# A change to a kernel

A Trainium2 kernel in raw Bass. Each change is traced through the code before it is run; then its result is given, and at the end why.

## The inputs

From the reference program:

~~~python
D_MODEL = 1024
BATCH = 1
SEQ = 128
DEPTH = 2
DEC_BATCH = 1
DEC_SEQ = 512
PAST_LEN = 128
GRID_W = 64
N_BRANCH = 4
BRANCH_W = 256
CONV_W = 3
GQA_HEADS = 4
GQA_KV_HEADS = 2
GQA_GROUP = GQA_HEADS // GQA_KV_HEADS
GQA_HEAD_DIM = 64
RET_HEADS = 4
RET_KEY_DIM = 64
RET_VAL_DIM = 64
RET_CHUNK = 128
DIFF_HEADS = 4
DIFF_HEAD_DIM = 32
Q_BLOCK = 128
ROPE_THETA = 10000.0
EPS = 1e-6
GQA_Q_W = GQA_HEADS * GQA_HEAD_DIM
GQA_KV_W = GQA_KV_HEADS * GQA_HEAD_DIM
RET_QK_W = RET_HEADS * RET_KEY_DIM
RET_V_W = RET_HEADS * RET_VAL_DIM
DIFF_QK_W = DIFF_HEADS * 2 * DIFF_HEAD_DIM
DIFF_V_W = DIFF_HEADS * 2 * DIFF_HEAD_DIM
IN_WIDTHS = (
    BRANCH_W, BRANCH_W, BRANCH_W, BRANCH_W,
    GQA_Q_W, GQA_KV_W, GQA_KV_W, BRANCH_W,
    RET_QK_W, RET_QK_W, RET_V_W, BRANCH_W,
    DIFF_QK_W, DIFF_QK_W, DIFF_V_W, BRANCH_W,
)
IN_W = sum(IN_WIDTHS)
kernel_name = "hybrid_prefix_diffusion_step"
~~~

The reference program's inputs, by name, type and shape:

~~~text
x_prompt: float32 [1, 128, 1024]
x_sample: float32 [1, 512, 1024]
cache_gqa_k: float32 [1, 2, 128, 2, 64]
cache_gqa_v: float32 [1, 2, 128, 2, 64]
cache_diff_k: float32 [1, 2, 128, 4, 2, 32]
cache_diff_v: float32 [1, 2, 128, 4, 64]
state_ret: float32 [1, 2, 2, 4, 64, 64]
c: float32 [1, 1024]
c_ctx: float32 [1024]
w_ada: float32 [2, 1024, 3072]
b_ada: float32 [2, 3072]
norm_gain: float32 [2, 1024]
w_in: float32 [2, 1024, 3840]
conv_w: float32 [2, 3, 256]
gqa_q_gain: float32 [2, 64]
gqa_k_gain: float32 [2, 64]
ret_decay: float32 [2, 2, 4]
diff_lambda: float32 [2, 4, 32]
diff_norm_gain: float32 [2, 64]
w_branch: float32 [2, 4, 256, 1024]
w_mgate: float32 [2, 1024, 4096]
w_out: float32 [2, 1024, 1024]
final_gain: float32 [1024]
~~~

## The kernel

This version passes the check below. Parts that the changes do not touch are left out, as marked.

~~~python
import math
from contextlib import ExitStack
import concourse.bass as bass
import concourse.mybir as mybir
from concourse.alu_op_type import AluOpType as ALU
ACT = mybir.ActivationFunctionType
AX = mybir.AxisListType
F32 = mybir.dt.float32
F32R = mybir.dt.float32r
P = 128
DM = 1024
KT = DM // P
DEPTH = 2
NT = 5
TOK = NT * P
HALF = TOK // 2
GRID_W = 64
RAW = 2
EARLY = 6
EARLY_SLOTS = [2, 3, 4, 5, 1]
CW = 256
WARM_ADA, WARM_TURN = 1, 2
WK = KT + 2
EPS = 1e-6
KEYS = 5 * P
CTX_KEYS = 5
O_SCALE = 2.0 ** -30
LAMBDA_INIT = [0.8 - 0.6 * math.exp(-0.3 * l) for l in range(DEPTH)]
A_BG, A_CG, A_IN, A_GATE = 0, 256, 512, 768
B_Q, B_KV, B_GATE = 1024, 1280, 1536
C_Q, C_K, C_V, C_GATE = 1792, 2048, 2304, 2560
D_Q, D_K, D_V, D_GATE = 2816, 3072, 3328, 3584
R_GAIN, R_BADA, R_CONV, R_CTX, R_C, R_END = 0, 16, 64, 76, 84, 92
C_ID, C_ONE, C_RF, C_GF, C_RB, C_GB, C_POS, C_HALF, C_END = 0, 128, 256, 384, 512, 640, 768, 772, 780
ROPE_B, ROPE_D = 4 * 2 * 64, 4 * 2 * 32
class Step:
    def __init__(self, kind, l=0, br="", t=0, h=0, n=0, kt=0, what="", part=0, comps=(), src="", col=0, branch=None,
                 c=0, blk=0, half=0, j=0, pi=0, dest="", b=0, k=0, q=0, of=None):
        self.of = of
        self.kind, self.l, self.br, self.t, self.h, self.n, self.kt = kind, l, br, t, h, n, kt
        self.what, self.part, self.comps, self.src, self.col, self.branch = what, part, comps, src, col, branch
        self.c, self.blk, self.half, self.j, self.pi, self.dest, self.b, self.k, self.q = c, blk, half, j, pi, dest, b, k, q
def spread(main, side):
    out, at = [], 0
    for i, m in enumerate(main):
        out += m
        upto = (i + 1) * len(side) // len(main)
        for s in side[at:upto]:
            out += s
        at = upto
    return out
def staged(rows):
    n = max(g for g, _, _ in rows) + 1
    out = [[] for _ in range(n)]
    for g, _, steps in sorted(rows, key=lambda r: (r[0], r[1])):
        out[g] += steps
    return out
def key_groups(l, br):
    rows = []
    for i, kt in enumerate([0, CTX_KEYS, 1, 2, 3, 4]):
        rows.append((i, 5, [Step("cat", l=l, br=br, what="k", kt=kt)]))
        rows.append((i + 1, 0, [Step("turn", l=l, br=br, what="k", kt=kt)]))
    return staged(rows)
def query_groups(l, br):
    rows = []
# ... lines 66 to 91 left out
                rows.append((e + 2, 3, [Step("oturn", l=l, br=br, t=t)]))
                rows.append((e + 3, 11, [Step("onorm", l=l, br=br, t=t, part=0)]))
                rows.append((e + 5, 11, [Step("onorm", l=l, br=br, t=t, part=1)]))
                rows.append((e + 7, 3, [Step("yturn", l=l, br=br, t=t)]))
    return staged(rows)
def retention_groups(l):
    rows = []
    for t in range(NT):
        rows.append((2 * t, 5, [Step("kdecay", l=l, t=t)]))
        rows.append((2 * t + 2, 0, [Step("delta", l=l, t=t)]))
    for i in range(3):
        rows.append((2 * NT + 2 + i, 9 * (i > 0), [Step("scan", l=l, part=i)]))
    g = 2 * NT
    for t in range(NT):
        rows.append((g, 6, [Step("qdecay", l=l, t=t)]))
        rows.append((g + 2, 3, [Step("rturn", l=l, t=t)]))
        rows.append((g + 4, 2, [Step("rscore", l=l, t=t)]))
        rows.append((g + 6, 1, [Step("rout", l=l, t=t)]))
        rows.append((g + 9, 0, [Step("oturn", l=l, br="C", t=t)]))
        rows.append((g + 9, 7, [Step("onorm", l=l, br="C", t=t, part=0)]))
        rows.append((g + 10, 8, [Step("onorm", l=l, br="C", t=t, part=1)]))
        rows.append((g + 12, 4, [Step("yturn", l=l, br="C", t=t)]))
        g += 4
    return staged(rows)
def make_plan():
    plan = []
    n_chunk = [0]
    def chunk(l, src, col, branch=None):
        c = Step("load", l=l, n=n_chunk[0], src=src, col=col, branch=branch)
        n_chunk[0] += 1
        return c
    def pieces(c):
        return [Step("split", l=c.l, n=c.n, part=i, of=c) for i in range(4 if c.branch is None else 5)]
# ... lines 125 to 128 left out
        def ysplits(br):
            return [Step("ysplit", l=l, br=br, half=h) for h in range(2)]
        def tok(src, col, dest):
            c = chunk(l, src, col)
            return c, [[Step("ztok", l=l, n=c.n, t=t, dest=dest)] for t in range(NT)]
# ... lines 134 to 148 left out
        def feat(col, dest):
            c = chunk(l, "w_in", col)
            return c, [[Step("zfeat", l=l, n=c.n, blk=b, half=h, dest=dest)] for b in range(2) for h in range(2)]
        def gates(i, pi, q):
            c = chunk(l, "w_mgate", i * DM + q * CW, branch=i)
            return c, [[Step("gate", l=l, n=c.n, blk=b, half=h),
                        Step("branch", l=l, n=c.n, blk=b, half=h, j=2 * q + b, pi=pi)]
                       for b in range(2) for h in range(2)]
# ... lines 157 to 168 left out
        def units(ch):
            out = []
            for c, us in ch:
                for k, u in enumerate(us):
                    out += [[("chunk", c, 2, 1)] * (k == 0) + [Step("pass", l=l, n=c.n, q=0, of=u[0])], [Step("pass", l=l, n=c.n, q=1, of=u[0])], u]
            return out
        def pair(two):
            (ck, _), (cq, _) = two
            k, q = units(two[:1]), units(two[1:])
            k[0][0], q[0] = ("chunk", ck, 1, 1), q[0][1:]
            q[9] = [("chunk", cq, 1, 1)] + q[9]
            kt, qt = ([sum(x[3 * t:3 * t + 3], []) for t in range(NT)] for x in (k, q))
            out = [kt[0]]
            for t in range(NT - 1):
                out += [kt[t + 1], qt[t]]
            return out + [qt[NT - 1]]
# ... lines 185 to 187 left out
            def quarter(j):
                return [Step("adat", l=0, c=4 + j, part=j % 2), *[Step("warm", part=WARM_TURN)] * (j == 2), Step("scales", l=0, part=j), Step("hquarter", l=0, part=j)]
# ... lines 190 to 317 left out
            due = [(at, s) for at, s in due if at > passes]
    assert not later and not due
    return number(out)
def number(plan):
    n = dict.fromkeys(("big", "big_act", "out", "bk", "tg", "tp", "hturn", "to", "sc", "maps", "exps", "rscore",
                       "adat", "adav", "adas", "pieces", "raw", "pow", "es", "head", "comb", "cat", "hstat", "ysplit", "msplit", "mod",
                       "square", "qturn", "kdecay", "qdecay", "ada", "asplit", "vec", "bkd", "kturn", "bturn"), 0)
    raw_total = [0] * EARLY
    chunk_used, first_piece = {}, {}
    pieces_of, es_turn, head_to, qslot_sc, last_big = {}, {}, {}, {}, {}
    raws, comb_of, v_tiles, z_tiles = {}, {}, {}, {}
    for s in plan:
        k = s.kind
        s.before = dict(n)
# ... lines 332 to 403 left out
        if k in ("turn", "pt", "hturn", "rturn") and not (k == "turn" and s.br == "B" and s.what == "q"):
            s.tp = n["tp"]
            s.tp_h = n["hturn"]
            s.tp_k = n["kturn"]
            n["tp"] += 1
            n["kturn"] += k == "turn" and s.what == "k"
        if k == "hturn":
            s.of = s
            n["hturn"] += 1
        if k in ("pv", "oturn", "yturn", "delta", "rout", "adat") or (k == "turn" and s.br == "B" and s.what == "q"):
            s.to = n["to"]
            n["to"] += 1
        if k in ("map", "rscore"):
# ... lines 417 to 478 left out
            if k in ("hstat", "vec"):
                n[k] += 1
        if k == "adat":
            s.rows_need = n["bkd"] - 1 + s.part
        if k in ("ysplit", "adat"):
            n[k] += 1
        if k in ("msplit", "kdecay", "qdecay", "square"):
            n[k] += 1
    o_last, fm_last = {}, 0
    outs = {(s.l, s.t): s.big + 1 for s in plan if s.kind == "out"}
    for s in plan:
        if s.kind == "square":
            s.of.squared = s.before["square"]
# ... lines 492 to 514 left out
def build(nc, t_in, t_out, x_mid, gate_rows):
    plan = make_plan()
    ctx = ExitStack()
    with ctx:
        def sb(name, shape, dt=F32):
            return ctx.enter_context(nc.sbuf_tensor(name, shape, dt))
        def bank(name, cols=512):
            return ctx.enter_context(nc.psum_tensor(name, [P, cols], F32))
        def sem(name):
            return ctx.enter_context(nc.semaphore(name))
# ... lines 525 to 530 left out
        za = sb("za", [P, NT, 512])
# ... lines 532 to 540 left out
        gy = sb("gy", [P, 2, TOK])
        tg = sb("tg", [P, 2, HALF])
        ra = sb("ra", [P, 512])
        rb = sb("rb", [P, 512])
        o_s = sb("o_s", [P, 2, 256])
        cst = sb("cst", [P, 256])
        small = sb("small", [P, C_END - C_HALF])
        mask = sb("mask", [P, DEPTH, 4, P])
        rope_b = sb("rope_b", [P, 4, 2, 64])
        rope_d = sb("rope_d", [P, 4, 2, 32])
        cols = sb("cols", [P, R_END])
        cond_w = sb("cond_w", [P, 2 * KT + 32])
        mod = sb("mod", [P, DEPTH, 24, 2])
        gs = sb("gs", [P, KT, 2])
        qk_gain = sb("qk_gain", [P, DEPTH, 2, 64])
        d_gain = sb("d_gain", [P, DEPTH, 64])
        neg_lam = sb("neg_lam", [P, DEPTH])
        lg = sb("lg", [P, DEPTH, 2, 4])
        dq = sb("dq", [P, DEPTH, 4, 2])
        dk = sb("dk", [P, DEPTH, 4, 2])
        cd = sb("cd", [P, DEPTH, 4])
        kc = sb("kc", [P, 256])
        st = sb("st", [P, 8])
        rs = sb("rs", [P, 8])
        ssum = sb("ssum", [P, NT])
# ... lines 566 to 568 left out
        e_sum = sb("e_sum", [P, 8])
        e_inv = sb("e_inv", [P, 2, 4, 2])
        ratio = sb("ratio", [P, 4])
        ident, ones = cst[:, 0:P], cst[:, P:2 * P]
        E, PT, CAT = 0, 4 * TOK, 6 * TOK
        catb = work[:, CAT:CAT + 1024]
        x_res = [za[:, 0:2, :].rearrange("p a b -> p (a b)"), za[:, 2:4, :].rearrange("p a b -> p (a b)"),
                 zv[:, 0:4, :].rearrange("p a b -> p (a b)"), work[:, E:E + 1024],
                 work[:, E + 1024:E + 2048]]
        gate_bc = work[:, PT:PT + 2048].rearrange("p (c n) -> p c n", c=2)
        final_gain = merged[:, 0:2, :].rearrange("p a b -> p (a b)")[:, 0:DM]
        mflat = merged[:, :, :].rearrange("p a b -> p (a b)")
        x_scaled = lambda l, t: mflat[:, (t % 2) * DM:(t % 2 + 1) * DM] if l else x_res[t]
        def raw_slot(i):
            return w_raw[:, i, 0:KT, :] if i < RAW else early_raw[:, i - RAW, :, :] if i < 5 else mflat[:, 0:KT * CW].rearrange("p (k n) -> p k n", k=KT)
        def ada_half(s):
            return raw_slot(s.slot).rearrange("p (a b) n -> p a (b n)", b=2)
        def raw_rows(s):
            a, b = s.rows
            return raw_slot(s.of.slot)[:, a:b, :] if b <= KT else w_raw[:, s.of.slot, a:b, :]
# ... lines 589 to 596 left out
        rel, pos = shape_c[:, 0:4 * P].rearrange("p (a n) -> p a n", a=4), shape_c[:, 4 * P:4 * P + 4]
        decay = work[:, PT + 5 * P:PT + 9 * P]
        neg_half = small[:, 0:8]
        rt = work[:, E:E + 1024].rearrange("p (k n) -> p k n", k=8)
# ... lines 601 to 604 left out
        G = [bank("G0"), bank("G1")]
        BK = bank("BK")
        S = bank("S", 1024)
        TP = bank("TP", 1024)
        TO = bank("TO")
        raw_in = [sem(f"raw_in{i}") for i in range(EARLY)]
        small_in = sem("small_in")
# ... lines 612 to 619 left out
        big_done, big_evac, out_evac = sem("big_done"), sem("big_evac"), sem("out_evac")
        bk_done, bk_evac, tg_used = sem("bk_done"), sem("bk_evac"), sem("tg_used")
        tp_done, tp_evac, h_half = sem("tp_done"), sem("tp_evac"), sem("h_half")
        to_done, to_evac = sem("to_done"), sem("to_evac")
# ... lines 624 to 628 left out
        hh_done, hl_done = sem("hh_done"), sem("hl_done")
        hq_act, hq_dve, hq_hi = sem("hq_act"), sem("hq_dve"), sem("hq_hi")
        y_ready, yh_done, yl_done = sem("y_ready"), sem("yh_done"), sem("yl_done")
        mh_done, ml_done = sem("mh_done"), sem("ml_done")
        onorm_done = sem("onorm_done")
        kdec_done, qdec_done, scan_done = sem("kdec_done"), sem("qdec_done"), sem("scan_done")
        gate_out, gate_in = sem("gate_out"), sem("gate_in")
        x_added, x_new, stored, cache_out = sem("x_added"), sem("x_new"), [sem(f"stored{t}") for t in range(NT)], sem("cache_out")
        y_stored = sem("y_stored")
        first_in = [sem(f"first_in{i}") for i in range(4)]
        dve_step, act_step = sem("dve_step"), sem("act_step")
        setup_act, setup_dve, setup_pe, mod_done = sem("setup_act"), sem("setup_dve"), sem("setup_pe"), sem("mod_done")
        vec_done = sem("vec_done")
# ... lines 642 to 655 left out
        def raw_chunk(s):
            return t_in[s.src][s.l][:, s.col:s.col + CW].rearrange("(k p) c -> p k c", p=P)
        block = ctx.enter_context(nc.Block())
        @block.sync
        def _(sp):
            sp.dma_start(table[R_CTX:R_C, :], t_in["c_ctx"].rearrange("(r c) -> r c", c=P)).then_inc(tables_in, 16)
            sp.dma_start(table[R_C:R_END, :], t_in["c"].rearrange("b (r c) -> (b r) c", c=P)).then_inc(tables_in, 16)
            sp.dma_start(cst[:, :], t_in["consts"][:, 0:256]).then_inc(tables_in, 16)
            sp.dma_start(table[R_GAIN:R_BADA, :], t_in["norm_gain"].rearrange("l (r c) -> (l r) c", c=P)).then_inc(tables_in, 16)
            sp.dma_start(table[R_BADA:R_CONV, :], t_in["b_ada"].rearrange("l (r c) -> (l r) c", c=P)).then_inc(tables_in, 16)
            sp.dma_start(table[R_CONV:R_CTX, :], t_in["conv_w"].rearrange("l k (r c) -> (l k r) c", c=P)).then_inc(tables_in, 16)
            sp.dma_start(small[:, :], t_in["consts"][:, C_HALF:C_END]).then_inc(small_in, 16)
            for s in plan:
                if s.kind in ("load", "asplit"):
                    if s.last and s.last.kind == "load":
                        sp.wait_ge(lo_done, s.last.last_piece)
                    elif s.last and s.last.q == 1:
                        sp.wait_ge(ada_used, s.last.a + 1)
                    elif s.last:
                        sp.wait_ge(ada_added, s.last.last_use)
                    if s.kind == "asplit":
                        sp.dma_start(ada_half(s), t_in["w_ada"][s.l][4 * P * s.half:4 * P * (s.half + 1), 512 * s.c:512 * s.c + 512]
                                     .rearrange("(k p) c -> p k c", p=P)).then_inc(raw_in[s.slot], 16)
                        continue
                    if s.kind == "load" and s.n == 0:
                        for i in range(4):
                            sp.dma_start(raw_slot(s.slot)[:, 2 * i:2 * i + 2, :], raw_chunk(s)[:, 2 * i:2 * i + 2, :]).then_inc(first_in[i], 16)
                        continue
                    sp.dma_start(raw_slot(s.slot), raw_chunk(s)).then_inc(raw_in[s.slot], 16)
                    if s.kind == "load" and s.branch is not None:
                        q = (s.col % DM)
                        sp.dma_start(w_raw[:, s.slot, KT:WK, :],
                                     t_in["w_branch"][s.l, s.branch][:, q:q + CW].rearrange("(k p) c -> p k c", p=P)
                                     ).then_inc(raw_in[s.slot], 16)
                if s.kind == "xfirst":
                    sp.dma_start(x_res[s.t], x_tile(0, s.t)).then_inc(x_in[s.t], 16)
                    if s.t == NT - 1:
                        sp.dma_start(shape_c, t_in["consts"][:, C_RF:C_HALF]).then_inc(consts_in, 16)
                        sp.dma_start(lg[:, :, :, :].rearrange("p l a h -> p (l a h)"),
                                      t_in["ret_decay"].rearrange("l a h -> (l a h)").partition_broadcast(P)).then_inc(params_in, 16)
                        sp.dma_start(rb[:, 0:256], t_in["diff_lambda"].rearrange("l a d -> (l a d)").partition_broadcast(P)).then_inc(params_in, 16)
                        sp.dma_start(qk_gain[:, :, 0, :], t_in["gqa_q_gain"].partition_broadcast(P)).then_inc(params_in, 16)
                        sp.dma_start(qk_gain[:, :, 1, :], t_in["gqa_k_gain"].partition_broadcast(P)).then_inc(params_in, 16)
                        sp.dma_start(d_gain[:, :, :], t_in["diff_norm_gain"].partition_broadcast(P)).then_inc(params_in, 16)
                        sp.dma_start(rope_b[:, :, :, :], t_in["rope_b"].rearrange("p (t a n) -> p t a n", t=4, a=2)).then_inc(consts_in, 16)
                        sp.dma_start(rope_d[:, :, :, :], t_in["rope_d"].rearrange("p (t a n) -> p t a n", t=4, a=2)).then_inc(consts_in, 16)
                if s.kind == "ynorm":
                    sp.wait_ge(x_new, 2 * s.t + s.part + 1)
                    half = slice(512 * s.part, 512 * s.part + 512)
                    sp.dma_start(y_tile(s.t)[:, half], x_res[s.t][:, half]).then_inc(y_stored, 16)
            sp.wait_ge(y_stored, 32 * NT)
        @block.gpsimd
        def _(pool):
            for t in range(2):
                pool.dma_start(x_res[t], x_tile(0, t)).then_inc(x_in[t], 16)
            pool.wait_ge(small_in, 16)
            for s in plan:
                if s.kind == "hstat":
                    if s.t == (0 if s.l else 2):
                        if s.l > 0:
                            pool.wait_ge(to_done, s.before["to"])
                        pool.dma_start(kc[:, :], t_in["cache_diff_k"][0, s.l].rearrange("t h c d -> t (h c d)")).then_inc(cache_in, 16)
                        pool.dma_start(zv[:, NT, :], t_in["cache_diff_v"][0, s.l].rearrange("t h d -> t (h d)")).then_inc(cache_in, 16)
# ... lines 719 to 784 left out
        def kv_view(br, what, src):
            if what == "q":
                c = catb[:, 0:512].rearrange("p (m a b d) -> p m a b d", m=4, a=2, b=2)
                x = src.rearrange("p (m d) -> p m d", m=4).unsqueeze(2).broadcast_to([P, 4, 2, 32])
                return x, c[:, :, 0, :, :], c[:, :, 1, :, :]
            m, d = (8, 32) if br == "D" else (2, 64)
            c = catb[:, 0:2 * m * d].rearrange("p (m w d) -> p m w d", m=m, w=2)
            return src[:, 0:m * d].rearrange("p (m d) -> p m d", m=m), c[:, :, 0, :], c[:, :, 1, :]
        def cat_source(s):
            if s.what == "k":
                return kc[:, :] if s.kt == 0 else za[:, 0 if s.kt == CTX_KEYS else s.kt, 256:512]
            return za[:, s.t, 128 * s.part:128 * s.part + 128]
        def key_slots(s, upper):
            a, b = (64, 128) if upper else (0, 64)
            blocks = 4 if s.br == "D" else 2
            src = TP[a:b, 0:blocks * P].rearrange("p (m n) -> p m n", m=blocks)
            keys = slice(s.kt * P, (s.kt + 1) * P)
            own, other = (int(upper), int(upper)) if s.br == "D" else (0, 1)
            return src, k_stack[a:b, own:2 * blocks:2, keys], k_stack[64 - a:128 - a, other:2 * blocks:2, keys]
        def cat_tile(s):
            return s.t if s.what == "q" else 0 if s.kt == CTX_KEYS else s.kt
        def e_slot(i):
            return work[:, E + i * TOK:E + (i + 1) * TOK]
        def p_slot(m):
            at = (PT, PT + TOK, E + 2 * TOK, E + 3 * TOK)[m.p_slot] + m.p_at
            return work[:, at:at + (P if m.t == 0 else TOK)]
        def y_source(br):
            return merged[:, 2:4, :] if br == "A" else gy[:, :, :]
        A_SLOT = {"bg": 0, "cg": 2, "in": 4, "agate": 6}
        @block.scalar
        def _(act):
            steps = [0]
            def after(ins):
                steps[0] += 1
                ins.then_inc(act_step, 1)
                act.wait_ge(act_step, steps[0])
            act.wait_ge(cols_ready, 1)
            nc.scalar.activation(tanh_c, cols[:, R_CTX:R_END], ACT.Tanh, scale=0.5).then_inc(tanh_done, 1)
            for s in plan:
                k = s.kind
                if k == "decays" and s.part == 0:
                    act.wait_ge(setup_dve, 1)
                    after(nc.scalar.activation(o_s[:, 0, 0:16], o_s[:, 0, 0:16], ACT.Exp, scale=-1.0))
                    nc.scalar.activation(o_s[:, 0, 16:32], o_s[:, 0, 0:16], ACT.Ln, bias=1.0).then_inc(setup_act, 1)
                    nc.scalar.activation(e_sum[:, 0:4], msq[:, 0:4], ACT.Exp).then_inc(setup_act, 1)
                elif k == "mask":
                    i = 4 * s.l + s.h
                    act.wait_ge(setup_dve, 2)
                    if s.h == 0:
                        for d in range(2):
                            nc.scalar.activation(dq[:, s.l, :, d], lg[:, s.l, d, :], ACT.Exp, scale=pos[:, d:d + 1])
                            nc.scalar.activation(dk[:, s.l, :, d], lg[:, s.l, d, :], ACT.Exp, scale=pos[:, 2 + d:3 + d])
                            nc.scalar.activation(cd[64 * d:64 * d + 64, s.l, :], lg[64 * d:64 * d + 64, s.l, d, :], ACT.Exp, scale=float(P))
                    if i >= 2:
                        act.wait_ge(mask_done, i - 1)
                    for d in range(2):
                        nc.scalar.activation(decay[:, P * (2 * (i % 2) + d):P * (2 * (i % 2) + d + 1)],
                                             rel[:, 2 * d, :], ACT.Exp, scale=lg[:, s.l, d, s.h:s.h + 1]).then_inc(mask_exp, 1)
                if k == "split":
                    if s.n:
# ... lines 845 to 851 left out
                    a, b = s.rows
                    nc.scalar.activation(w_hi[:, s.n % 2, a:b, :], raw_rows(s), ACT.Copy).then_inc(hi_done, 1)
                elif k == "hstat":
                    if s.l == 0:
# ... lines 856 to 902 left out
                if k in ("ztok", "zfeat", "gate"):
# ... lines 904 to 920 left out
                    if k == "ztok":
                        t = s.t
                        dests = s.what if s.pi else [s.dest]
                        for i, dest in enumerate(dests):
# ... lines 925 to 932 left out
                            ins = nc.scalar.activation(dst, z, ACT.Copy, scale=scale)
                        ins.then_inc(big_evac, 1)
                    elif k == "zfeat":
                        half = slice(s.half * HALF, (s.half + 1) * HALF)
                        dst = gy[:, s.blk, half] if s.dest == "gate" else merged[:, A_SLOT[s.dest] + s.blk, half]
                        if s.dest in ("gate", "agate"):
                            nc.scalar.activation(dst, g[:, 0:HALF], ACT.Copy, scale=0.25)
                            nc.scalar.activation(tg[:, s.tg % 2, :], g[:, 0:HALF], ACT.Tanh, scale=0.5).then_inc(big_evac, 1)
                        else:
                            nc.scalar.activation(dst, g[:, 0:HALF], ACT.Copy).then_inc(big_evac, 1)
                    else:
                        nc.scalar.activation(tg[:, s.tg % 2, :], g[:, 0:HALF], ACT.Tanh, scale=0.5).then_inc(big_evac, 1)
                elif k == "cat":
                    if s.what == "k" and s.kt == 0:
                        act.wait_ge(cache_in, 64 * s.l + (32 if s.br == "D" else 64))
                    elif (s.br, cat_tile(s)) == ("D", 0):
                        act.wait_ge(big_evac, s.before["big_act"])
                    else:
                        act.wait_ge(vec_done, vec_index[(s.l, s.br, cat_tile(s))])
                    act.wait_ge(tp_done, s.cat_free)
                    if s.br == "B":
                        act.wait_ge(to_done, s.cat_free_to)
                    x, hi, lo = kv_view(s.br, s.what, cat_source(s))
                    nc.scalar.activation(hi.bitcast(F32R), x, ACT.Copy).then_inc(cat_hi, 1)
                elif k == "turn" and s.br == "B" and s.what == "q":
                    act.wait_ge(to_done, s.to + 1)
                    act.wait_ge(sc_done, s.q_free)
                    raw = TO[:, 0:2 * P].rearrange("p (m n) -> p m n", m=2)
                    nc.scalar.activation(q_stack[0:64, s.qs % 2, 0:4:2, :], raw[0:64], ACT.Copy)
                    nc.scalar.activation(q_stack[64:128, s.qs % 2, 1:4:2, :], raw[64:128], ACT.Copy).then_inc(q_high, 1)
                elif k == "turn":
                    act.wait_ge(tp_done, s.tp + 1)
                    if s.what == "k":
                        act.wait_ge(sc_done, s.before["sc"])
                        src, own, other = key_slots(s, False)
                        nc.scalar.activation(own, src, ACT.Copy)
                        nc.scalar.activation(other, src, ACT.Copy).then_inc(tp_evac, 1)
                    else:
                        act.wait_ge(sc_done, s.q_free)
                        nc.scalar.activation(q_stack[:, s.qs % 2, :, :], TP[:, 0:512].rearrange("p (m n) -> p m n", m=4),
                                             ACT.Copy).then_inc(tp_evac, 1)
                elif k == "map":
                    if s.l > 0 and (s.br, s.t, s.h) == ("D", 0, 0):
                        for t in (3, 4):
                            act.wait_ge(stored[t], 16 * s.l)
                        act.wait_ge(to_done, s.before["to"])
                    act.wait_ge(max_ready, s.map + 1)
                    for i, c in enumerate(s.comps):
                        if s.e_free[i]:
                            act.wait_ge(tp_done, s.e_free[i])
                        col = (s.es + i) % 8
                        if s.t == 0:
# ... lines 985 to 990 left out
                elif k == "pt":
                    n = P if s.t == 0 else TOK
                    act.wait_ge(tp_done, s.tp + 1)
                    if s.pt_free:
                        act.wait_ge(to_done, s.pt_free)
                    nc.scalar.activation(p_slot(s), TP[:, 0:n], ACT.Copy).then_inc(tp_evac, 1)
                elif k == "rturn":
                    act.wait_ge(to_done, s.before["to"])
                    act.wait_ge(tp_done, s.tp + 1)
                    nc.scalar.activation(rt, TP[:, :].rearrange("p (k n) -> p k n", k=8), ACT.Copy).then_inc(tp_evac, 1)
                elif k == "ysplit":
                    if s.br == "A":
                        act.wait_ge(y_ready, 4 * s.l + 2 * s.half + 2)
                    else:
                        act.wait_ge(to_evac, s.before["to"])
                    act.wait_ge(bk_done, s.before["bk"])
                    half = slice(s.half * HALF, (s.half + 1) * HALF)
                    nc.scalar.activation(y_hi[:, :, half], y_source(s.br)[:, :, half], ACT.Copy).then_inc(yh_done, 1)
                elif k == "msplit":
                    act.wait_ge(tg_used, s.before["tg"])
                    act.wait_ge(big_done, s.before["big"])
                    t = slice(s.t * P, (s.t + 1) * P)
                    nc.scalar.activation(h_hi[:, :, t], merged[:, :, t], ACT.Copy).then_inc(mh_done, 1)
        @block.vector
        def _(dve):
            steps = [0]
            def after(*ins):
                for i in ins:
                    i.then_inc(dve_step, 1)
                steps[0] += len(ins)
                dve.wait_ge(dve_step, steps[0])
            V = nc.vector
            def ask_rstd(s, src, m, width, scratch, eps=EPS):
                after(V.tensor_tensor(scratch, src, src, ALU.mult))
                dve.wait_ge(pow_done, s.pow - 1)
                after(V.tensor_reduce(msq[:, 0:m], scratch, AX.X, ALU.add))
                V.tensor_scalar(st[:, 0:m], msq[:, 0:m], 1.0 / width, eps, ALU.mult, ALU.add).then_inc(pow_ask, 1)
# ... lines 1028 to 1039 left out
            for s in plan:
# ... lines 1041 to 1053 left out
                    dve.wait_ge(setup_act, 2)
                    for l in range(DEPTH):
                        after(V.tensor_scalar(neg_lam[:, l:l + 1], e_sum[:, 2 * l + 1:2 * l + 2], LAMBDA_INIT[l], None, ALU.subtract))
                        after(V.tensor_tensor(neg_lam[:, l:l + 1], neg_lam[:, l:l + 1], e_sum[:, 2 * l:2 * l + 1], ALU.subtract))
                    V.tensor_tensor(lgf, lgf, o_s[:, 0, 16:32], ALU.subtract).then_inc(setup_dve, 1)
                    dve.wait_ge(setup_dve, 2)
                elif k == "mask":
                    i = 4 * s.l + s.h
                    dve.wait_ge(mask_exp, 2 * (i + 1))
                    f, b = (decay[:, P * (2 * (i % 2) + d):P * (2 * (i % 2) + d + 1)] for d in range(2))
                    after(V.tensor_tensor(f, f, rel[:, 1, :], ALU.mult), V.tensor_tensor(b, b, rel[:, 3, :], ALU.mult))
                    V.tensor_tensor(mask[:, s.l, s.h, :], f, b, ALU.add).then_inc(mask_done, 1)
                if k == "lowpart":
# ... lines 1067 to 1070 left out
                if k == "ada":
                    if s.half == 0:
                        continue
                    dve.wait_ge(ada_used, s.a + 1)
                    dve.wait_ge(to_done, s.before["to"])
                    for part in range(2):
                        V.tensor_copy(ada_rows[:, part * CW:(part + 1) * CW], BK[:, part * CW:(part + 1) * CW]).then_inc(bk_evac, 1)
                elif k == "adat":
                    dve.wait_ge(to_done, s.to + 1)
                    b0 = R_BADA + 24 * s.l + 2 * s.c
                    m = mod[:, s.l, 2 * s.c:2 * s.c + 2, :]
# ... lines 1082 to 1324 left out
                elif k == "delta":
                    dve.wait_ge(tp_done, s.before["tp"])
                    dve.wait_ge(to_done, s.to + 1)
                    src = TO[:, 0:256].rearrange("p (h n) -> p h n", h=4)
                    if s.t == 0:
# ... lines 1330 to 1342 left out
                        after(V.tensor_tensor(tmp, states[a:a + 64, at, :, :], cd[a:a + 64, s.l, :].unsqueeze(2).broadcast_to([64, 4, 64]), ALU.mult))
                        ins = V.tensor_tensor(states[a:a + 64, to, :, :], states[a:a + 64, to, :, :], tmp, ALU.add)
                        if i < 2:
                            after(ins)
                        else:
                            ins.then_inc(scan_done, 1)
                elif k == "qdecay":
                    dve.wait_ge(tp_done, s.before["tp"])
                    x = za[:, s.t, 0:256].rearrange("p (h d) -> p h d", h=4).unsqueeze(2).broadcast_to([P, 4, 2, 64])
                    V.tensor_tensor(catb[:, 0:512].rearrange("p (h a d) -> p h a d", h=4, a=2), x,
                                    dq[:, s.l, :, :].unsqueeze(3).broadcast_to([P, 4, 2, 64]), ALU.mult).then_inc(qdec_done, 1)
                elif k == "rscore":
                    dve.wait_ge(to_done, s.before["to"])
                    dve.wait_ge(sc_done, s.sc + 1)
                    V.tensor_tensor(smask.rearrange("p (i a) n -> p a i n", a=2),
                                    S[:, :].rearrange("p (a i n) -> p a i n", a=2, i=4)[:, :, 0:2, :],
                                    mask[:, s.l, :, :].rearrange("p (i a) n -> p a i n", a=2), ALU.mult).then_inc(sm_done, 1)
                elif k == "rout":
                    dve.wait_ge(to_done, s.to + 1)
                    V.tensor_copy(o_fm, TO[:, 0:256]).then_inc(to_evac, 1)
                elif k == "msplit":
# ... lines 1364 to 1378 left out
                elif k == "ystat":
                    dve.wait_ge(pow_done, s.pow - 1)
                    dve.wait_ge(sq_done, NT + s.before["square"])
                    after(V.tensor_reduce(ssum[:, s.t:s.t + 1], qsum[:, s.t, :], AX.X, ALU.add))
                    V.tensor_scalar(st[:, s.t:s.t + 1], ssum[:, s.t:s.t + 1], 1.0 / DM, EPS, ALU.mult, ALU.add).then_inc(pow_ask, 1)
# ... lines 1384 to 1390 left out
        def _(pe):
            mm = nc.tensor.matmul
            def tp_free(s):
                if s.tp:
                    pe.wait_ge(tp_evac, s.tp)
                if s.tp_h:
                    pe.wait_ge(h_half, s.tp_h)
                if s.tp_k:
                    pe.wait_ge(k_upper, s.tp_k)
            pe.wait_ge(tables_in, 16 * 6)
            nc.tensor.transpose(TP[:, 0:R_END], table[0:R_END, :], ident[0:R_END, 0:R_END]).then_inc(setup_pe, 1)
            pe.wait_ge(cond_ready, 1)
            for s in plan:
                k = s.kind
                if k in ("pass", "ztok", "zfeat", "gate", "out"):
                    i = s.q if k == "pass" else 2
# ... lines 1407 to 1409 left out
                    if i == 0 and s.bank_free:
                        pe.wait_ge(big_evac if s.bank_free[0] == "act" else out_evac, s.bank_free[1])
                    if s.kind == "ztok" and s.dest in ("dk", "dq"):
                        pe.wait_ge(hl_done if i else hh_done, NT * s.l + s.t + 1)
                    elif s.kind == "out":
                        pe.wait_ge(ml_done if i else mh_done, NT * s.l + s.t + 1)
                    else:
                        pe.wait_ge(hl_done, NT * (s.l + 1))
                    pe.wait_ge(hi_done, s.pieces if s.piece0 is None or i else s.piece0 + 1)
                    w = s.n % 2
                    token = s.kind in ("ztok", "out")
# ... lines 1421 to 1543 left out
                elif k == "pv":
# ... lines 1545 to 1551 left out
                    for b in s.comps:
                        for i, vt in enumerate(tiles):
                            for c in range(2):
                                v = 64 * (2 * b + c) if s.br == "D" else 64 * b
                                ins = mm(TO[64 * c:64 * c + 64, P * b:P * b + P], zv[:, vt, v:v + 64],
                                         p_slot(s.turns[2 * b + c])[:, i * P:(i + 1) * P],
                                         start=i == 0, stop=i == len(tiles) - 1, tile_position=(0, 64 * c))
                    ins.then_inc(to_done, 1)
                elif k == "oturn":
                    pe.wait_ge(to_evac, s.to)
                    for b in range(2):
                        ins = nc.tensor.transpose(TO[:, b * P:(b + 1) * P], o_fm[:, b * P:(b + 1) * P], ident)
                    ins.then_inc(to_done, 1)
                elif k == "yturn":
                    pe.wait_ge(to_evac, s.to)
                    pe.wait_ge(onorm_done, on_index[(s.l, s.br, s.t)])
                    for b in range(2):
                        ins = nc.tensor.transpose(TO[:, b * P:(b + 1) * P], o_s[:, s.t % 2, b * P:(b + 1) * P], ident)
                    ins.then_inc(to_done, 1)
                elif k == "delta":
                    pe.wait_ge(to_evac, s.to)
                    pe.wait_ge(kdec_done, NT * s.l + s.t + 1)
                    for h in range(4):
                        ins = mm(TO[:, 64 * h:64 * h + 64], kdec[:, h, :, :].rearrange("p a n -> p (a n)"), zv[:, s.t, 64 * h:64 * h + 64],
                                 start=True, stop=True)
                    ins.then_inc(to_done, 1)
                elif k == "rturn":
                    tp_free(s)
                    pe.wait_ge(qdec_done, NT * s.l + s.t + 1)
                    for i in range(8):
                        src = catb[:, i * P:(i + 1) * P] if i < 4 else za[:, s.t, (i - 4) * P:(i - 3) * P]
                        ins = nc.tensor.transpose(TP[:, i * P:(i + 1) * P], src, ident)
                    ins.then_inc(tp_done, 1)
                elif k == "rscore":
                    if s.sc_exp:
                        pe.wait_ge(exp_done, s.sc_exp)
                    if s.sc_sm:
                        pe.wait_ge(sm_done, s.sc_sm)
                    if s.before["adas"]:
                        pe.wait_ge(as_evac, s.before["adas"])
                    pe.wait_ge(tp_evac, s.before["tp"])
                    for h in range(4):
                        r = slice(64 * (h % 2), 64 * (h % 2) + 64)
                        at = 512 * (h % 2) + P * (h // 2)
                        ins = mm(S[:, at:at + P], rt[r, 6 + h // 2, :], rt[r, 4 + h // 2, :], start=True, stop=True)
                    ins.then_inc(sc_done, 1)
                elif k == "rout":
                    pe.wait_ge(to_evac, s.to)
                    pe.wait_ge(sm_done, s.before["rscore"])
                    if s.t:
                        pe.wait_ge(scan_done, 2 * (s.l + 1))
                    for b in range(2):
                        for c in range(2):
                            h = 2 * b + c
                            ins = mm(TO[64 * c:64 * c + 64, P * b:P * b + P], zv[:, s.t, 64 * h:64 * h + 64], smask[:, h, :],
                                     start=True, stop=s.t == 0, tile_position=(0, 64 * c))
                        for c in range(2 if s.t else 0):
                            h = 2 * b + c
                            ins = mm(TO[64 * c:64 * c + 64, P * b:P * b + P], states[:, s.t - 1, h, :], rt[:, h, :],
                                     start=False, stop=True, tile_position=(0, 64 * c))
                    ins.then_inc(to_done, 1)
INS = ["x_prompt", "x_sample", "cache_gqa_k", "cache_gqa_v", "cache_diff_k", "cache_diff_v", "state_ret", "c", "c_ctx",
       "w_ada", "b_ada", "norm_gain", "w_in", "conv_w", "gqa_q_gain", "gqa_k_gain", "ret_decay", "diff_lambda",
       "diff_norm_gain", "w_branch", "w_mgate", "w_out", "final_gain"]
OUTS = [("y_prompt", (1, P, DM)), ("y_sample", (1, 4 * P, DM)), ("gqa_k", (1, DEPTH, P, 2, 64)), ("gqa_v", (1, DEPTH, P, 2, 64)),
        ("diff_k", (1, DEPTH, P, 4, 2, 32)), ("diff_v", (1, DEPTH, P, 4, 64)), ("state", (1, DEPTH, 2, 4, 64, 64))]
def shape_constants(np):
# ... lines 1619 to 1622 left out
    rel = (np.arange(P)[None, :] - np.arange(P)[:, None]).astype(f)
    c[:, C_RF:C_RF + P], c[:, C_GF:C_GF + P] = np.maximum(rel, 0), rel >= 0
    c[:, C_RB:C_RB + P], c[:, C_GB:C_GB + P] = np.maximum(-rel, 0), rel <= 0
    p = np.arange(P)
    c[:, C_POS:C_POS + 4] = np.stack([p + 1, P - p, P - 1 - p, p], 1)
    c[:, C_HALF:C_HALF + 8] = -0.5
    tabs = []
    for dim in (64, 32):
        t = np.arange(4 * P)
        inv = (10000.0 ** (-np.arange(dim // 4, dtype=f) / f(dim // 4))).astype(f)
        ang = np.concatenate([(t // GRID_W)[:, None].astype(f) * inv, (t % GRID_W)[:, None].astype(f) * inv], -1)
        cos, sin = np.cos(ang), np.sin(ang)
        tab = np.stack([np.concatenate([cos, cos], -1), np.concatenate([-sin, sin], -1)], 1).astype(f)
        tabs.append(np.ascontiguousarray(tab.reshape(4, P, 2, dim).transpose(1, 0, 2, 3).reshape(P, -1)))
    return c, tabs[0], tabs[1]
def kernel(**inputs):
# ... lines 1639 to 1644 left out
    t_in = {n: nc.dram_tensor("in_" + n, a.shape, F32, kind="ExternalInput").ap() for n, a in arrays.items()}
    t_out = {n: nc.dram_tensor("out_" + n, shape, F32, kind="ExternalOutput").ap() for n, shape in OUTS}
    x_mid = nc.dram_tensor("x_mid", (NT * P, DM), F32, kind="Internal").ap()
    gate_rows = nc.dram_tensor("gate_rows", (DEPTH, 2, DM), F32, kind="Internal").ap()
# ... lines 1649 to 1652 left out
~~~

## The check

Each version is built for the chip and then run in the instruction-level simulator with its race detector on. The run must end, and the outputs must be finite and agree with the reference within bounds. A version can fail by a data race, a semaphore race, a deadlock, NaN or inf, wrong values, a read of memory that it has not written, or a refusal by the build. The simulator fills memory that was never written with NaN and refuses most reads of bytes that still belong to an earlier tile.

## Change 1, to the kernel above

~~~diff
--- before.py
+++ after.py
@@ -31,7 +31,7 @@
 C_Q, C_K, C_V, C_GATE = 1792, 2048, 2304, 2560
 D_Q, D_K, D_V, D_GATE = 2816, 3072, 3328, 3584
 R_GAIN, R_BADA, R_CONV, R_CTX, R_C, R_END = 0, 16, 64, 76, 84, 92
-C_ID, C_ONE, C_RF, C_GF, C_RB, C_GB, C_POS, C_HALF, C_END = 0, 128, 256, 384, 512, 640, 768, 772, 780
+C_ID, C_ONE, C_RF, C_GF, C_RB, C_GB, C_POS, C_HALF, C_QPOS, C_END = 0, 128, 256, 384, 512, 640, 768, 772, 780, 1036
 ROPE_B, ROPE_D = 4 * 2 * 64, 4 * 2 * 32
 class Step:
     def __init__(self, kind, l=0, br="", t=0, h=0, n=0, kt=0, what="", part=0, comps=(), src="", col=0, branch=None,
@@ -95,7 +95,7 @@
                 rows.append((e + 7, 3, [Step("yturn", l=l, br=br, t=t)]))
     return staged(rows)
 def retention_groups(l):
-    rows = []
+    rows = [(2 * NT, 0, [Step("qtable", l=l)])]
     for t in range(NT):
         rows.append((2 * t, 5, [Step("kdecay", l=l, t=t)]))
         rows.append((2 * t + 2, 0, [Step("delta", l=l, t=t)]))
@@ -103,7 +103,6 @@
         rows.append((2 * NT + 2 + i, 9 * (i > 0), [Step("scan", l=l, part=i)]))
     g = 2 * NT
     for t in range(NT):
-        rows.append((g, 6, [Step("qdecay", l=l, t=t)]))
         rows.append((g + 2, 3, [Step("rturn", l=l, t=t)]))
         rows.append((g + 4, 2, [Step("rscore", l=l, t=t)]))
         rows.append((g + 6, 1, [Step("rout", l=l, t=t)]))
@@ -321,7 +320,7 @@
 def number(plan):
     n = dict.fromkeys(("big", "big_act", "out", "bk", "tg", "tp", "hturn", "to", "sc", "maps", "exps", "rscore",
                        "adat", "adav", "adas", "pieces", "raw", "pow", "es", "head", "comb", "cat", "hstat", "ysplit", "msplit", "mod",
-                       "square", "qturn", "kdecay", "qdecay", "ada", "asplit", "vec", "bkd", "kturn", "bturn"), 0)
+                       "square", "qturn", "kdecay", "ada", "asplit", "vec", "bkd", "kturn", "bturn", "rdec"), 0)
     raw_total = [0] * EARLY
     chunk_used, first_piece = {}, {}
     pieces_of, es_turn, head_to, qslot_sc, last_big = {}, {}, {}, {}, {}
@@ -407,6 +406,7 @@
             s.tp_k = n["kturn"]
             n["tp"] += 1
             n["kturn"] += k == "turn" and s.what == "k"
+            n["rdec"] += k == "rturn" and s.t > 0
         if k == "hturn":
             s.of = s
             n["hturn"] += 1
@@ -482,7 +482,7 @@
             s.rows_need = n["bkd"] - 1 + s.part
         if k in ("ysplit", "adat"):
             n[k] += 1
-        if k in ("msplit", "kdecay", "qdecay", "square"):
+        if k in ("msplit", "kdecay", "square"):
             n[k] += 1
     o_last, fm_last = {}, 0
     outs = {(s.l, s.t): s.big + 1 for s in plan if s.kind == "out"}
@@ -544,7 +544,9 @@
         rb = sb("rb", [P, 512])
         o_s = sb("o_s", [P, 2, 256])
         cst = sb("cst", [P, 256])
-        small = sb("small", [P, C_END - C_HALF])
+        small = sb("small", [P, C_QPOS - C_HALF])
+        qpos = sb("qpos", [P, 2, P])
+        lg_rows = sb("lg_rows", [P, DEPTH, 2, 2])
         mask = sb("mask", [P, DEPTH, 4, P])
         rope_b = sb("rope_b", [P, 4, 2, 64])
         rope_d = sb("rope_d", [P, 4, 2, 32])
@@ -556,7 +558,6 @@
         d_gain = sb("d_gain", [P, DEPTH, 64])
         neg_lam = sb("neg_lam", [P, DEPTH])
         lg = sb("lg", [P, DEPTH, 2, 4])
-        dq = sb("dq", [P, DEPTH, 4, 2])
         dk = sb("dk", [P, DEPTH, 4, 2])
         cd = sb("cd", [P, DEPTH, 4])
         kc = sb("kc", [P, 256])
@@ -572,6 +573,7 @@
         ident, ones = cst[:, 0:P], cst[:, P:2 * P]
         E, PT, CAT = 0, 4 * TOK, 6 * TOK
         catb = work[:, CAT:CAT + 1024]
+        q_table = catb[:, 0:512].rearrange("p (a m n) -> p a m n", a=2, m=2)
         x_res = [za[:, 0:2, :].rearrange("p a b -> p (a b)"), za[:, 2:4, :].rearrange("p a b -> p (a b)"),
                  zv[:, 0:4, :].rearrange("p a b -> p (a b)"), work[:, E:E + 1024],
                  work[:, E + 1024:E + 2048]]
@@ -632,6 +634,7 @@
         mh_done, ml_done = sem("mh_done"), sem("ml_done")
         onorm_done = sem("onorm_done")
         kdec_done, qdec_done, scan_done = sem("kdec_done"), sem("qdec_done"), sem("scan_done")
+        qpos_in, rows_ready, qtable_done = sem("qpos_in"), sem("rows_ready"), sem("qtable_done")
         gate_out, gate_in = sem("gate_out"), sem("gate_in")
         x_added, x_new, stored, cache_out = sem("x_added"), sem("x_new"), [sem(f"stored{t}") for t in range(NT)], sem("cache_out")
         y_stored = sem("y_stored")
@@ -664,7 +667,7 @@
             sp.dma_start(table[R_GAIN:R_BADA, :], t_in["norm_gain"].rearrange("l (r c) -> (l r) c", c=P)).then_inc(tables_in, 16)
             sp.dma_start(table[R_BADA:R_CONV, :], t_in["b_ada"].rearrange("l (r c) -> (l r) c", c=P)).then_inc(tables_in, 16)
             sp.dma_start(table[R_CONV:R_CTX, :], t_in["conv_w"].rearrange("l k (r c) -> (l k r) c", c=P)).then_inc(tables_in, 16)
-            sp.dma_start(small[:, :], t_in["consts"][:, C_HALF:C_END]).then_inc(small_in, 16)
+            sp.dma_start(small[:, :], t_in["consts"][:, C_HALF:C_QPOS]).then_inc(small_in, 16)
             for s in plan:
                 if s.kind in ("load", "asplit"):
                     if s.last and s.last.kind == "load":
@@ -691,6 +694,7 @@
                     sp.dma_start(x_res[s.t], x_tile(0, s.t)).then_inc(x_in[s.t], 16)
                     if s.t == NT - 1:
                         sp.dma_start(shape_c, t_in["consts"][:, C_RF:C_HALF]).then_inc(consts_in, 16)
+                        sp.dma_start(qpos[:, :, :], t_in["consts"][:, C_QPOS:C_END].rearrange("p (a n) -> p a n", a=2)).then_inc(qpos_in, 16)
                         sp.dma_start(lg[:, :, :, :].rearrange("p l a h -> p (l a h)"),
                                       t_in["ret_decay"].rearrange("l a h -> (l a h)").partition_broadcast(P)).then_inc(params_in, 16)
                         sp.dma_start(rb[:, 0:256], t_in["diff_lambda"].rearrange("l a d -> (l a d)").partition_broadcast(P)).then_inc(params_in, 16)
@@ -832,7 +836,6 @@
                     act.wait_ge(setup_dve, 2)
                     if s.h == 0:
                         for d in range(2):
-                            nc.scalar.activation(dq[:, s.l, :, d], lg[:, s.l, d, :], ACT.Exp, scale=pos[:, d:d + 1])
                             nc.scalar.activation(dk[:, s.l, :, d], lg[:, s.l, d, :], ACT.Exp, scale=pos[:, 2 + d:3 + d])
                             nc.scalar.activation(cd[64 * d:64 * d + 64, s.l, :], lg[64 * d:64 * d + 64, s.l, d, :], ACT.Exp, scale=float(P))
                     if i >= 2:
@@ -950,6 +953,8 @@
                     else:
                         act.wait_ge(vec_done, vec_index[(s.l, s.br, cat_tile(s))])
                     act.wait_ge(tp_done, s.cat_free)
+                    if s.before["rdec"]:
+                        act.wait_ge(qdec_done, s.before["rdec"])
                     if s.br == "B":
                         act.wait_ge(to_done, s.cat_free_to)
                     x, hi, lo = kv_view(s.br, s.what, cat_source(s))
@@ -994,10 +999,18 @@
                     if s.pt_free:
                         act.wait_ge(to_done, s.pt_free)
                     nc.scalar.activation(p_slot(s), TP[:, 0:n], ACT.Copy).then_inc(tp_evac, 1)
+                elif k == "qtable":
+                    act.wait_ge(rows_ready, 1)
+                    act.wait_ge(qpos_in, 16)
+                    act.wait_ge(tp_done, s.before["tp"])
+                    for a in range(2):
+                        for m in range(2):
+                            ins = nc.scalar.activation(q_table[:, a, m, :], qpos[:, a, :], ACT.Exp, scale=lg_rows[:, s.l, a, m:m + 1])
+                    ins.then_inc(qtable_done, 1)
                 elif k == "rturn":
                     act.wait_ge(to_done, s.before["to"])
                     act.wait_ge(tp_done, s.tp + 1)
-                    nc.scalar.activation(rt, TP[:, :].rearrange("p (k n) -> p k n", k=8), ACT.Copy).then_inc(tp_evac, 1)
+                    nc.scalar.activation(rt[:, 4:8, :], TP[:, 0:512].rearrange("p (k n) -> p k n", k=4), ACT.Copy).then_inc(tp_evac, 1)
                 elif k == "ysplit":
                     if s.br == "A":
                         act.wait_ge(y_ready, 4 * s.l + 2 * s.half + 2)
@@ -1057,6 +1070,8 @@
                         after(V.tensor_tensor(neg_lam[:, l:l + 1], neg_lam[:, l:l + 1], e_sum[:, 2 * l:2 * l + 1], ALU.subtract))
                     V.tensor_tensor(lgf, lgf, o_s[:, 0, 16:32], ALU.subtract).then_inc(setup_dve, 1)
                     dve.wait_ge(setup_dve, 2)
+                    after(V.tensor_copy(lg_rows[0:64, :, :, :], lg[0:64, :, :, 0:4:2]))
+                    V.tensor_copy(lg_rows[64:128, :, :, :], lg[64:128, :, :, 1:4:2]).then_inc(rows_ready, 1)
                 elif k == "mask":
                     i = 4 * s.l + s.h
                     dve.wait_ge(mask_exp, 2 * (i + 1))
@@ -1346,11 +1361,16 @@
                             after(ins)
                         else:
                             ins.then_inc(scan_done, 1)
-                elif k == "qdecay":
-                    dve.wait_ge(tp_done, s.before["tp"])
-                    x = za[:, s.t, 0:256].rearrange("p (h d) -> p h d", h=4).unsqueeze(2).broadcast_to([P, 4, 2, 64])
-                    V.tensor_tensor(catb[:, 0:512].rearrange("p (h a d) -> p h a d", h=4, a=2), x,
-                                    dq[:, s.l, :, :].unsqueeze(3).broadcast_to([P, 4, 2, 64]), ALU.mult).then_inc(qdec_done, 1)
+                elif k == "rturn" and s.t:
+                    dve.wait_ge(tp_evac, s.tp + 1)
+                    dve.wait_ge(to_done, s.before["to"])
+                    dve.wait_ge(qtable_done, s.l + 1)
+                    for a in range(2):
+                        for odd in range(2):
+                            r = slice(64 * odd, 64 * odd + 64)
+                            ins = V.tensor_tensor(rt[64 * a:64 * a + 64, odd:4:2, :], rt[r, 4:6, :],
+                                                  q_table[r, a, :, :], ALU.mult)
+                    ins.then_inc(qdec_done, 1)
                 elif k == "rscore":
                     dve.wait_ge(to_done, s.before["to"])
                     dve.wait_ge(sc_done, s.sc + 1)
@@ -1577,10 +1597,9 @@
                     ins.then_inc(to_done, 1)
                 elif k == "rturn":
                     tp_free(s)
-                    pe.wait_ge(qdec_done, NT * s.l + s.t + 1)
-                    for i in range(8):
-                        src = catb[:, i * P:(i + 1) * P] if i < 4 else za[:, s.t, (i - 4) * P:(i - 3) * P]
-                        ins = nc.tensor.transpose(TP[:, i * P:(i + 1) * P], src, ident)
+                    pe.wait_ge(big_evac, s.before["big_act"])
+                    for i in range(4):
+                        ins = nc.tensor.transpose(TP[:, i * P:(i + 1) * P], za[:, s.t, i * P:(i + 1) * P], ident)
                     ins.then_inc(tp_done, 1)
                 elif k == "rscore":
                     if s.sc_exp:
@@ -1600,6 +1619,7 @@
                     pe.wait_ge(sm_done, s.before["rscore"])
                     if s.t:
                         pe.wait_ge(scan_done, 2 * (s.l + 1))
+                        pe.wait_ge(qdec_done, s.before["rdec"])
                     for b in range(2):
                         for c in range(2):
                             h = 2 * b + c
@@ -1626,6 +1646,7 @@
     p = np.arange(P)
     c[:, C_POS:C_POS + 4] = np.stack([p + 1, P - p, P - 1 - p, p], 1)
     c[:, C_HALF:C_HALF + 8] = -0.5
+    c[:, C_QPOS:C_QPOS + 2 * P] = np.concatenate([p + 1, P - p])[None, :]
     tabs = []
     for dim in (64, 32):
         t = np.arange(4 * P)
~~~

### Trace

1. Hunks in order.
- Constants: `C_QPOS` = 780, `C_END` = 1036.
- `retention_groups`: adds `qtable` at group 10, priority 0; drops `qdecay`.
- `number`: drops `qdecay`, adds `rdec`, counted for `rturn` with `t > 0`.
- Buffers: `small` stays [128, 8]; new `qpos` [128,2,128] and `lg_rows` [128,2,2,2]; `dq` removed; `q_table` is a view of `catb[:, 0:512]` as [p, a, m, n].
- Semaphores: `qpos_in`, `rows_ready`, `qtable_done`.
- SP: the `small` load ends at `C_QPOS`; new load of `qpos`.
- ACT: `dq` activation removed; `cat` waits on `qdec_done`; new `qtable`; `rturn` copies only `TP[:, 0:512]` into `rt[:, 4:8, :]`.
- DVE: two copies into `lg_rows`; `qdecay` replaced by four `tensor_tensor` under `rturn` with `s.t`.
- PE: `rturn` waits on `big_evac` and does four transposes; `rout` waits on `qdec_done`.
- `shape_constants`: fills columns 780 to 1035.

2. Space and constants. Per partition, `qpos` adds 1024 bytes, `lg_rows` 32, and `dq` returns 64. The growth is under 1 KiB and the total cannot be formed from the printed buffers. Columns 780:1036 are 256 wide, equal to `qpos` 2 × 128 and to `np.concatenate([p + 1, P - p])`. The allocation of `c` is left out.

3. `lg_rows`. Is `lg` final when copied? `V.tensor_tensor(lgf, lgf, ...).then_inc(setup_dve, 1)` is followed by `dve.wait_ge(setup_dve, 2)`, and the copies come after that wait. The definition of `lgf` is left out. Rows 0:64 take heads 0 and 2 (`0:4:2`), rows 64:128 take heads 1 and 3. Shapes are [64,2,2,2] on both sides, one input each. `after(...)` completes the first copy before the second is issued, so `rows_ready` = 1 covers both.

4. `qtable` on ACT. Its inputs are guarded by `rows_ready` ≥ 1 and `qpos_in` ≥ 16; `qpos_in` has a single DMA, so 16 means all bytes landed. It overwrites `catb[:, 0:512]`, last read by PE `turn` transposes, and `act.wait_ge(tp_done, s.before["tp"])` covers all of those counted in `tp`. The `B`/`q` turns count in `to`, and `qtable` has no `to_done` wait. The ACT step of each `B`/`q` turn itself waits `to_done` ≥ `s.to + 1`; whether another read counted in `to` precedes it unguarded depends on where `kdec` lives, left out. For layer 1, the layer 0 DVE reads of `q_table` are closed by the new `act.wait_ge(qdec_done, s.before["rdec"])` in the `cat` steps, value 4, for any `cat` placed between.

5. Counts on `qdec_done`. One increment per `rturn` with t = 1..4: values 1 to 4 in layer 0, 5 to 8 in layer 1. Groups: `rturn` t at 12 + 4t, `rout` t at 16 + 4t. Group 16 holds `rout` 0 (priority 1) before `rturn` 1 (priority 3). For `rout` 1 in group 20, `before["rdec"]` = 1, since `rturn` 2 follows at priority 3. For `rout` 4 it is 4 in layer 0 and 8 in layer 1. Each wait names exactly its own tile's increment, and each is reachable: DVE `rturn` needs `tp_evac` from ACT `rturn` of the same step and `qtable_done` = l + 1 from group 10.

6. PE and ACT `rturn`. PE lost `pe.wait_ge(qdec_done, ...)` and gained `pe.wait_ge(big_evac, s.before["big_act"])`, which orders the ACT evacuations into `za`. Any DVE work on `za[:, t, 0:512]` is in lines left out. Can ACT overwrite `rt[:, 4:6]` for tile t + 1 while DVE still reads it for tile t? ACT waits `to_done` ≥ `before["to"]`, which includes `rout` t, and `rout` t waited on `qdec_done` for tile t. For t = 0 DVE reads nothing. DVE's writes to `rt[:, 0:4]` wait on the same `to_done` value, so the earlier `rout` has finished reading them.

7. Values. `rt[r, 4 + m, :]` holds head 2m + odd, transposed, on partitions 64·odd onward. `q_table[r, a, m, n]` = exp(`qpos[a, n]` × lg[l, a, 2m + odd]). The output `rt[64a:64a+64, odd:4:2, :]` has slots odd and odd + 2, which are heads 2m + odd, with direction a on rows 64a. The old layout was the transposed `catb` block h with columns (a, d), scaled by exp(lg × `pos[:, a]`), where `pos` columns 0 and 1 are p + 1 and P − p. The two agree.

8. Legality of the four `tensor_tensor`. Both inputs use the slice `r`, so they start on the same partition, 0 or 64. The Trainium skill, "VectorE: DVE Perf Modes", states that the back end compares the start partitions of the SBUF inputs and refuses a mismatch, and that the hang case needs inputs from different quadrants; neither condition holds. The output starts at 64a, which for a ≠ odd differs from the inputs; that page treats a change of output quadrant as a case that holds an instruction. All operands are fp32 SBUF, shapes [64,2,128].

9. Completion signals. The four DVE writes are disjoint: (a, odd) = (0,0) rows 0:64 slots 0,2; (0,1) rows 0:64 slots 1,3; (1,0) and (1,1) likewise on rows 64:128. None reads slots 0:4, so no same-engine dependency lies among them. Only the last carries `then_inc(qdec_done, 1)`, and only the last of four activations carries `qtable_done`. The Trainium skill, "PSUM — Partial Sum Buffer", gives these queues as strict FIFO and says an engine-attached update fires on that instruction's completion; it does not state completion order for the earlier three. This stays a possible weakness, not a shown fault.

10. The removed `qdecay` block. It carried `dve.wait_ge(tp_done, s.before["tp"])`, and its increment gated PE `rturn`. DVE `rturn` now waits on `tp_evac` ≥ `s.tp + 1`, which implies `tp_done` ≥ `s.tp + 1` for t ≥ 1. Within group 10, the DVE `scan` part 0 precedes the old `qdecay` and never relied on it. In the old order PE `rturn` also followed DVE `qdecay`, which had no wait for `za` of its own, so `za` was ordered through earlier DVE waits; the new `big_evac` wait names the ACT writer directly. ACT `rturn` 0 writes `rt`, which aliases `work[:, E:E+1024]`, under the unchanged `to_done` wait.

11. First reads. `rt[:, 0:4]` is no longer written for t = 0. `rout` with t = 0 runs `range(2 if s.t else 0)`, zero trips, so it reads none of it. `rscore` reads slots 4 to 7 only, written by ACT and guarded by `pe.wait_ge(tp_evac, s.before["tp"])`. PE `rscore` and DVE `rturn` both only read `rt[:, 4:6]` in SBUF. In `rturn`, `TP` is read by ACT alone, one bank.

12. Weighing. No printed line shows a certain fault. Possible ones, by rank: an unordered access to `catb` around `qtable` through lines left out, then a build objection to the shifted output partitions, then space. The riskiest new access is the DVE read of `q_table` in `catb` against the next `cat` write, closed by `act.wait_ge(qdec_done, s.before["rdec"])`. The forecast is a pass.

Verdict before the run: it passes the check (chance of passing: 62 in 100).

### Result

The version passed the check.

## Why change 1 passed

A near version failed with a data race:

~~~text
PsumBankConflict: PSUM bank conflict (core 0): DVE READ(TP) and the earlier Activation READ(TP) both use PSUM bank 5, partitions 0-31, and nothing orders them: the earlier instruction is Activation instruction #476 and engine DVE is only synchronized with Activation instructions through #475.
Prior Instruction I-1784 : ACT Activation wait:S[tp_done]>=69 out=[dt.float32@work_set+512:[[4864, 128], [1, 512]]] in=[dt.float32@TP_set:[[1024, 128], [1, 512]], 0, 1, 0] func=ActivationFunctionType.Copy  update:S[tp_evac]++1
[cut]
~~~

From that version to this one:

~~~diff
--- before.py
+++ after.py
@@ -407,5 +407,4 @@
             n["tp"] += 1
             n["kturn"] += k == "turn" and s.what == "k"
-            s.tp_r = n["rdec"]
             n["rdec"] += k == "rturn" and s.t > 0
         if k == "hturn":
@@ -1364,5 +1363,5 @@
                             ins.then_inc(scan_done, 1)
                 elif k == "rturn" and s.t:
-                    dve.wait_ge(tp_done, s.tp + 1)
+                    dve.wait_ge(tp_evac, s.tp + 1)
                     dve.wait_ge(to_done, s.before["to"])
                     dve.wait_ge(qtable_done, s.l + 1)
@@ -1370,5 +1369,5 @@
                         for odd in range(2):
                             r = slice(64 * odd, 64 * odd + 64)
-                            ins = V.tensor_tensor(rt[64 * a:64 * a + 64, odd:4:2, :], TP[r, 0:256].rearrange("p (m n) -> p m n", m=2),
+                            ins = V.tensor_tensor(rt[64 * a:64 * a + 64, odd:4:2, :], rt[r, 4:6, :],
                                                   q_table[r, a, :, :], ALU.mult)
                     ins.then_inc(qdec_done, 1)
@@ -1419,6 +1418,4 @@
                 if s.tp_k:
                     pe.wait_ge(k_upper, s.tp_k)
-                if s.tp_r:
-                    pe.wait_ge(qdec_done, s.tp_r)
             pe.wait_ge(tables_in, 16 * 6)
             nc.tensor.transpose(TP[:, 0:R_END], table[0:R_END, :], ident[0:R_END, 0:R_END]).then_inc(setup_pe, 1)
~~~

The change could most easily have broken where DVE's new `rturn` step takes the transposed queries. PE writes them, with the keys, to `TP[:, 0:512]`, and ACT copies that bank into `rt[:, 4:8, :]` with `then_inc(tp_evac, 1)`.

The near version had DVE read `TP[r, 0:256]` after `dve.wait_ge(tp_done, s.tp + 1)`, the same wait that ACT makes. Both readers were ordered behind PE but not against each other. The message prints the ACT copy (I-1784, `S[tp_done]>=69`, 512 columns of `TP` into `work`); the DVE side is cut off, but the only DVE read of `TP` that the repair removes is that `tensor_tensor`.

The deciding rule is in the message and in the Trainium skill, "PSUM — Partial Sum Buffer", which agree: two engines on one bank and quadrant at once collide, reads against reads included.

This version reads the SBUF copy `rt[r, 4:6, :]`, so in `rturn` ACT alone reads `TP`. `dve.wait_ge(tp_evac, s.tp + 1)` orders DVE behind that copy. With DVE off the bank in `rturn`, the `s.tp_r` wait in `tp_free` has nothing to guard; after an `rturn`, `pe.wait_ge(tp_evac, s.tp)` frees `TP`. ACT's next overwrite of `rt[:, 4:6]` waits on `to_done`, which counts the `rout` that waited on `qdec_done`. No chip run is shown.

The trace in hindsight. Step 11 decided it ("`TP` is read by ACT alone"), with the `tp_evac` wait of steps 5 and 10 and the overwrite order of step 6; the PSUM collision rule went unnamed. One sentence of step 10 is false: `scan` part 0 stands in group `2 * NT + 2` = 12, not in group 10, so it followed the old `qdecay` of tile 0 in group 10. The verdict does not rest on it.

Steps 2, 3, 4, 6 and 10 rested on left-out lines: the allocation of `c`, `lgf`, `kdec`, the branch order and DVE's work on `za`. The pass settles, for the build and simulator only, the space, the shifted output partitions, the `catb` ordering and step 9's single increments. Step 12 ranked `q_table` riskiest, while the near version failed at `TP`; no run of a version without the `cat` wait is shown.

To carry over. When a change gives a PSUM bank and quadrant a second reading engine, check that the two readers are ordered against each other; both waiting on the producer's semaphore is not enough. Where the second engine reads the SBUF copy instead, check that it waits for the copy and that the next copy waits for that read.
